# A change to a kernel

A Trainium2 kernel in raw Bass. Each change is traced through the code before it is run; then its result is given, and at the end why.

## The inputs

From the reference program:

~~~python
D_MODEL = 1024
BATCH = 1
SEQ = 256
DEPTH = 1
D_MIX = D_MODEL
D_CONV = D_MIX // 2
D_RET = D_MIX - D_CONV
N_RET_HEADS = 4
RET_HEAD_DIM = D_RET // N_RET_HEADS
CONV_WIDTH = 31
CHUNK = 128
D_FF = ((8 * D_MODEL // 3 + 255) // 256) * 256
D_PLE = 256
ROPE_BASE = 10000.0
EPS = 1e-6
D_IN = 2 * D_CONV + 4 * D_RET
DEPTH_2 = 2
GRID_W = 64
CTX_LEN = 256
N_MIXERS = 2
HEAD_DIM = 64
DA_HEADS = D_MODEL // (2 * HEAD_DIM)
NA_HEADS = D_MODEL // HEAD_DIM
NA_WIN_ROWS = 8
NA_WIN_COLS = 16
D_FF_2 = ((8 * D_MODEL + 3 * 256 - 1) // (3 * 256)) * 256
ROPE_THETA = 10000.0
Q_BLOCK = 128
_drawn_inputs = setup_inputs
def setup_inputs(seed=0):
    out = dict(first_inputs(seed))
    for name, value in second_inputs(seed + 1).items():
        if name != "x":
            out[name + "_2"] = value
    return out
def setup_inputs(seed=0):
    import zlib
    import numpy as np
    out = dict(_drawn_inputs(seed))
    spreads = {}
    factors = {'mix_pre_norm': 4.377,
     'conv_dw_b': 4.599,
     'conv_ln_w': 8.0,
     'conv_ln_b': 8.0,
     'mix_post_norm': 7.416,
     'ffn_pre_norm': 7.502,
     'ffn_post_norm': 8.0,
     'ple_post_norm': 8.0,
     'ada_b_2': 4.408,
     'norm_mix_2': 8.0,
     'norm_ffn_2': 5.067,
     'da_lambda_q1_2': 7.526,
     'da_lambda_k1_2': 8.0,
     'da_subln_2': 8.0,
     'na_rpb_2': 200.0,
     'norm_final_2': 23.274}
    for name, (base, spread) in spreads.items():
        noise = np.random.default_rng([zlib.crc32(name.encode()), seed]).standard_normal(out[name].shape)
        drawn = base * np.exp(spread * noise) if base else spread * noise
        out[name] = __import__('jax').numpy.asarray(drawn.astype(out[name].dtype))
    for name, factor in factors.items():
        out[name] = (out[name] * factor).astype(out[name].dtype)
    return out
~~~

## The kernel

This version passes the check below. Parts that the changes do not touch are left out, as marked.

~~~python
from contextlib import ExitStack
import numpy as np
import concourse.bass as bass
from concourse import mybir
F32 = mybir.dt.float32
F32R = mybir.dt.float32r
BF16 = mybir.dt.bfloat16
ALU = mybir.AluOpType
ACT = mybir.ActivationFunctionType
AX_X = mybir.AxisListType.X
P = 128
D = 1024
KT = D // P
SEQ = 256
NT = 2 * SEQ
# ... lines 16 to 19 left out
SLOTS = 4
# ... lines 21 to 50 left out
Q0, QP0 = 2 * PH["q0"].step0, PH["q0"].pair0
# ... lines 52 to 56 left out
def chunk_unit(n):
    j, m, half = n // CHUNK, n % CHUNK // 2, n % 2
    return Q0 + 8 * m + 2 * j + half
def set_of(w):
    return 1 if w >= WOVEN and w % 2 else 0
CTX_TILES = (range(0, 3), range(3, 6), range(6, KT))
XL_COUNT = {"m0": 6 * KT, "f0": 8 * KT, "m1": 10 * KT, "f1": 11 * KT}
SPREAD = ["pre1", "post1", "fpre1", "fpost1", "ple1", "m0", "f0", "m1", "f1", "final"]
SUMMED = {"post1": "out", "fpost1": "dn", "ple1": "pg", "f0": "wo0", "m1": "dn0", "f1": "wo1", "final": "dn1"}
NORMS = ["pre1", "c0", "post1", "fpre1", "fpost1", "ple1", "m0", "f0", "m1", "f1", "final"]
PCOLS = [("mix_pre", KT), ("mix_post", KT), ("ffn_pre", KT), ("ffn_post", KT), ("ple_post", KT), ("final", KT),
# ... lines 68 to 91 left out
def section(l, part):
    return KT * ([0, 1, 4, 2, 3, 5][part] if l == 0 else part)
# ... lines 94 to 106 left out
def build(nc, wall, wada, cond, xin, pin, par, tab, tab_ret, tab_rope, tab_mask, rpb, out):
    with ExitStack() as ctx:
        sems = {}
        def S(name):
            if name not in sems:
                sems[name] = ctx.enter_context(nc.semaphore(name))
            return sems[name]
# ... lines 114 to 119 left out
        def at(name, shape, offset, dt=F32):
            size = 4 * int(np.prod(shape[1:]))
            assert offset + size <= base + arena_bytes, (name, offset + size - base - arena_bytes)
            return nc.alloc_sbuf_tensor_at(name, shape, dt, offset=offset)
        def sb(name, shape, dt=F32):
            o = cursor[0]
            cursor[0] = (o + 4 * int(np.prod(shape[1:])) + 31) // 32 * 32
            return at(name, shape, o, dt)
        class Region:
            def __init__(self, offset, size):
                self.o, self.end = offset, offset + size
            def take(self, name, shape, dt=F32):
# ... lines 132 to 134 left out
                return at(name, shape, o, dt)
# ... lines 136 to 138 left out
        xh, xl = xhl[:, 0, :, :], xhl[:, 1, :, :]
# ... lines 140 to 149 left out
        mod = sb("mod", [P, 2, 48, 2])
        gsc = sb("gsc", [P, 2, 2, KT, 2])
        lam4 = sb("lam4", [P, 8])
        eps = sb("eps", [P, 1])
        idle = sb("idle", [P, 1])
        big_at = cursor[0]
        BIG = 4 * FT * NT * 2
        assert big_at + BIG <= base + arena_bytes, big_at + BIG - base - arena_bytes
# ... lines 158 to 164 stand in the diff
        sf = at("sf", [P, 2, 2, NT], y_at)
        sil = at("sil", [P, 2, NT], y_at)
        ft = at("ft", [P, 2, NT], y_at + 8 * NT)
        r = Region(big_at, BIG)
        u = r.take("u", [P, 16, SEQ])
        vb = r.take("vb", [P, 2, 512])
        up = r.take("up", [P, CONV_T, CONV_W - 1 + SEQ])
        cy = r.take("cy", [P, CONV_T, SEQ])
# ... lines 173 to 178 left out
        csb = at("csb", [P, 2, D], big_at + BIG - 8 * D)
        ada = at("ada", [P, ADA_SLOTS, D], big_at + BIG - 8 * D - 4 * D * ADA_SLOTS)
        ada_late = at("ada_late", [P, 2, D], y_at + 8 * D)
        spare = (prm_at + 4 * PAT["lam"][0] + 31) // 32 * 32
        unread = nc.alloc_sbuf_tensor_at("unread", [P, D], BF16, offset=spare)
        assert r.o <= big_at + BIG - 8 * D - 4 * D * ADA_SLOTS and spare + 2 * D <= base + arena_bytes
        mix = at("mix", [P, KT, SEQ], y_at)
        r = Region(big_at + 8 * FT * SEQ, BIG - 8 * FT * SEQ - 4 * D * (ADA_SLOTS + 2))
# ... lines 187 to 189 left out
        ppo = r.take("ppo", [P, KT, SEQ])
        r = Region(big_at, BIG)
# ... lines 192 to 197 left out
        qkl = at("qkl", [P, 2, 2, NT], qkl_at, F32R)
# ... lines 199 to 204 left out
        assert r.o <= big_at + BIG - 8 * D
        swh = at("sww", [P, KT, 2, SEQ], y_at)
        sww = swh[:].rearrange("p k m t -> p m k t")
        r = Region(big_at, BIG)
# ... lines 209 to 213 left out
        sm1 = at("sm1", [P, 4, 8], rstd_at)
        qks = r.take("qks", [P, 2, SEQ + NT], F32R)
        qksl = r.take("qksl", [P, 2, SEQ + NT], F32R)
        o1 = at("o1", [P, 2, D], y_at)
        e1 = at("e1", [P, 2, 2, 512], y_at + 8 * D)
        mask = at("mask", [P, SEQ], y_at + 12 * D)
        ps = ctx.enter_context(nc.psum_tensor("ps", [P, 8, 512], F32))
# ... lines 221 to 226 left out
        def sums(name):
            return rstd_ps if name == "c0" else sums_ps
# ... lines 229 to 234 left out
        def tile_bank(j, o, n, wide=False):
            return ps[:, j, o * SEQ:o * SEQ + SEQ] if n == SEQ and not wide else ps[:, 2 * j + o, 0:n]
        rope_ps = ps[:, 4, :].rearrange("p (a b) -> p a b", a=2)
        turned_ps = ps[:, 5, :].rearrange("p (a b) -> p a b", a=2)
        ret_ps = ps[:, 6:8, :]
        c0_acc = y[:, 4, SEQ:NT]
        sq_turned = at("sq_turned", [P, SEQ, KT], y_at)
# ... lines 242 to 247 stand in the diff
        def ada_slot(name, s):
            return ada_late[:, s, :] if name in ("gu0", "dn0") else ada[:, s, :]
        rstd_ps, sums_ps, acc_ps = ps[:, 4, :], ps[:, 7, 0:NT // P], ps[:, 7, SEQ:NT]
        conv_ps = ps[:, 6:8, :].rearrange("p a (b c) -> p (a b) c", b=2)
        def par_ap(name, a=0, n=None):
            o, w = PAT[name]
            n = w - a if n is None else n
            return prm[:, o + a:o + a + n]
        def run(eng, ph, body, peel=0):
# ... lines 257 to 259 left out
            elif ph.iters - peel == 1:
# ... lines 261 to 303 left out
        def _(sp):
# ... lines 305 to 321 left out
            def load_ada(name, i, s, moved=0):
# ... lines 323 to 327 left out
                if name == "gu0" and s == 0:
                    sp.wait_ge(S("xl_ready"), XL_COUNT["f0"])
# ... lines 330 to 432 left out
            for n in range(16):
# ... lines 434 to 437 left out
                if n == 0:
                    sp.wait_ge(S("xl_ready"), XL_COUNT["m1"] - KT)
                if n == 7:
                    sp.wait_ge(S("xl_ready"), XL_COUNT["m1"])
# ... lines 442 to 451 left out
        def _(pool):
# ... lines 453 to 466 left out
            def input_lows(src, xh0):
                for k in range(KT):
                    pool.wait_ge(S("xh_ready"), xh0 + k + 1)
                    nc.gpsimd.tensor_tensor(xl[:, k, 0:SEQ], src[:, k, 0:SEQ], xh[:, k, 0:SEQ].bitcast(F32), ALU.subtract)\
                        .then_inc(S("xl_ready"), 1)
# ... lines 472 to 520 left out
            for j in range(CHUNKS):
# ... lines 522 to 526 left out
                if j < CHUNKS - 1:
                    for u_ in range(Q0 + CHUNK * (j + 1) + 2, Q0 + CHUNK * (j + 2)):
                        low(u_, u_ % SLOTS)
            lows(Q0 + CHUNK * CHUNKS + 2, ends[1])
# ... lines 531 to 545 left out
        def _(act):
            def high(u_, n, slot):
                act.wait_ge(landed[slot], n * 16)
                act.wait_ge(units_done, u_ + 1)
                nc.scalar.activation(wh[:, slot, :, :], raw[:, slot, :, :], ACT.Copy).then_inc(hi_ready, 1)
            def high_step(ph, i, j):
                for half in range(2):
                    c = 2 * (ph.step0 + j + 1) + half
                    if isinstance(i, int) and c + 2 * ph.body * i >= UNITS:
                        return
                    high(i * (2 * ph.body) + c, i * (2 * ph.body // SLOTS) + (c // SLOTS + 1), c % SLOTS)
            def high_half(ph, i, j, half):
                c = 2 * (ph.step0 + j + 1) + half
                high(i * (2 * ph.body) + c, i * (2 * ph.body // SLOTS) + (c // SLOTS + 1), c % SLOTS)
            def second_step(ph):
                for half in range(2):
                    u_ = 2 * (ph.step0 + 1) + half
                    high(u_, u_ // SLOTS + 1, u_ % SLOTS)
            def stream_only(ph, peel=0):
                def body(i):
                    for j in range(ph.body):
                        high_step(ph, i, j)
                run(act, ph, body, peel)
            preloads = [0]
            def preload(func):
                if preloads[0]:
                    act.wait_ge(S("preloaded"), preloads[0])
                nc.scalar.activation(idle[:], eps[:], func).then_inc(S("preloaded"), 1)
                preloads[0] += 1
            def root(name, n, t0=0):
                act.wait_ge(S("sum_ready"), NORMS.index(name) + 1)
                nc.scalar.activation(rcol[:, t0 // P:n // P], sums(name)[:, t0 // P:n // P], ACT.Sqrt, scale=1.0 / D,
                                     bias=eps[:, 0:1]).then_inc(S("root_ready"), 1)
            def square_pair(ph, name, n, p, src=None):
# ... lines 580 to 586 left out
                elif n == NT and p == 3:
# ... lines 588 to 598 left out
            def stream_summed(ph, name, n, src=None):
                preload(ACT.Sqrt)
                for j in range(ph.steps):
                    if j or ph.name.replace("dn", "gu") not in JOINED:
                        high_step(ph, 0, j)
# ... lines 604 to 606 left out
                root(name, n)
            def norm(name, src, n, h_count=None, t0=0, between=None):
                preload(ACT.Sqrt)
                for k in range(KT):
                    if h_count is not None:
                        act.wait_ge(S("h_ready"), h_count + k + 1)
# ... lines 613 to 615 left out
                root(name, n, t0)
            def split(sem, count0, src, n, scale=None, between=None):
                for k in range(KT):
# ... lines 619 to 621 left out
                    nc.scalar.activation(xh[:, k, 0:n], src[:, k, 0:n], ACT.Copy,
                                         scale=1.0 if scale is None else scale[:, k:k + 1]).then_inc(S("xh_ready"), 1)
            def split_shifted(count0, l, shift, n):
                for k in range(KT):
                    act.wait_ge(S("xr_ready"), count0 + k + 1)
                    for c in range(n // SEQ):
                        t = slice(c * SEQ, c * SEQ + SEQ)
                        nc.scalar.activation(xh[:, k, t], y[:, k, t], ACT.Identity,
                                             bias=mod[:, l, section(l, shift) + k, c:c + 1]).then_inc(S("xh_ready"), 1)
# ... lines 631 to 637 stand in the diff
            preload(ACT.Sqrt)
            def high_tiles(tiles):
                for k in tiles:
                    act.wait_ge(S("xr_ready"), k + 1)
                    nc.scalar.activation(xh[:, k, 0:SEQ], raw_tile(k), ACT.Copy).then_inc(S("xh_ready"), 1)
            def square_tiles(tiles):
                for k in tiles:
                    act.wait_ge(S(f"x_in{k // HALF}"), 16)
                    nc.scalar.activation(sq_turned[:, :, k], h[:, k, 0:SEQ], ACT.Square).then_inc(S("sq_ready"), 1)
            high_tiles(range(HALF))
            high(0, 1, 0)
# ... lines 649 to 651 left out
            high(1, 1, 1)
            square_tiles(range(HALF, KT))
            high(2, 1, 2)
            high(3, 1, 3)
            high(4, 2, 0)
            high(5, 2, 1)
            root("pre1", SEQ)
            preload(ACT.Sigmoid)
            act.wait_ge(S("rstd_ready"), 1)
            nc.scalar.activation(rstd[:], rstd_ps[:, 0:SEQ], ACT.Copy).then_inc(S("rstd_kept"), 1)
# ... lines 662 to 670 left out
            for i in range(2):
                if i:
                    high_step(PH["in_u"], i, 0)
                act.wait_ge(S("gate_scaled"), i + 1)
                take(PH["in_u"], i, 0, u[:, 2 * i:2 * i + 2, :], pair_banks(0, SEQ), ACT.Sigmoid)
                if i:
                    high_step(PH["in_u"], i, 1)
            act.wait_ge(S("lam_dot"), 1)
            nc.scalar.activation(lam4[:, 2:4], lam4[:, 0:2], ACT.Exp).then_inc(S("lam_exp"), 1)
            def take_qkg(i):
# ... lines 681 to 686 left out
                for j in range(2):
                    high_step(PH["in_f"], i, j)
# ... lines 689 to 694 left out
            for j in range(2):
                ph = PH["in_v"]
                high_step(ph, 0, j)
# ... lines 698 to 711 left out
            preload(ACT.Sqrt)
# ... lines 713 to 721 left out
            nc.scalar.activation(ssq[:], ssq[:], ACT.Sqrt, scale=1.0 / P, bias=eps[:, 0:1]).then_inc(S("ret_root"), 1)
            act.wait_ge(S("ln_sum"), 2)
            nc.scalar.activation(rcol[:, 0:2], ln_sums, ACT.Sqrt, scale=1.0 / 512, bias=eps[:, 0:1])\
                .then_inc(S("ln_root"), 1)
            preload(ACT.Silu)
            for c in range(CONV_T, KT):
                act.wait_ge(S("mix_ret"), c // 2 - 1)
                nc.scalar.activation(xh[:, c, 0:SEQ], mix[:, c, :], ACT.Copy).then_inc(S("xh_ready"), 1)
            act.wait_ge(S("ln_scaled"), 1)
            for c in range(CONV_T):
                nc.scalar.activation(mix[:, c, :], cy[:, c, :], ACT.Silu, scale=par_ap("ln_w", c, 1),
                                     bias=par_ap("ln_b", c, 1)).then_inc(S("mix_conv"), 1)
                act.wait_ge(S("mix_conv"), c + 1)
                nc.scalar.activation(xh[:, c, 0:SEQ], mix[:, c, :], ACT.Copy).then_inc(S("xh_ready"), 1)
            act.dma_start(ptf[:], pin).then_inc(S("p_in"), 16)
            high_step(PH["out"], 0, 1)
# ... lines 738 to 744 left out
            high_step(PH["out"], 0, 2)
            preload(ACT.Sqrt)
            square_pair(PH["out"], "post1", SEQ, 2)
            high_step(PH["out"], 0, 3)
            high(PP0 + 2, (PP0 + 2) // SLOTS + 1, (PP0 + 2) % SLOTS)
            square_pair(PH["out"], "post1", SEQ, 3)
            root("c0", NT, SEQ)
            high(PP0 + 3, (PP0 + 3) // SLOTS + 1, (PP0 + 3) % SLOTS)
            root("post1", SEQ)
            def take_pp(pair):
# ... lines 755 to 758 left out
                nc.scalar.activation(ppo[:, 2 * pair:2 * pair + 2, :],
# ... lines 760 to 765 left out
            def gate_up(ph, n, f0):
                def body(i, ahead=0):
                    for j in range(2):
                        split = ph.name in JOINED
                        if j >= ahead and not split:
                            high_step(ph, i, j)
                        pair_done(act, ph, i, j)
                        act.wait_ge(S("f_lo"), i * 2 + (f0 + j + 1))
                        if split:
                            nc.scalar.activation(sf[:, :, j, SEQ:NT], ps[:, 2 * j:2 * j + 2, SEQ:NT], ACT.Copy)\
                                .then_inc(S(f"small_{ph.name}"), 1)
                            high_half(ph, i, j + 1, 0)
# ... lines 778 to 783 left out
                        if split:
                            high_half(ph, i, j + 1, 1)
                if ph.name == "gu1":
                    second_step(ph)
                if ph.name != "gu0":
                    preload(ACT.Silu)
# ... lines 790 to 792 left out
            gate_up(PH["gu"], SEQ, 0)
            stream_summed(PH["dn"], "fpost1", SEQ)
            second_step(PH["pg"])
            split("h_ready", KT, h, SEQ)
            ph = PH["pg"]
            preload(ACT.Sigmoid)
            for p in range(4):
                if p:
# ... lines 801 to 816 stand in the diff
                    norm("m0", h, SEQ, 2 * KT)
                split_part((3 + 2 * l) * KT, l, 0, range(KT), y[:, :, 0:SEQ])
                if l == 0:
                    preload(ACT.Exp)
                    for u_ in range(Q0 + AHEAD, Q0 + CHUNK + 2):
                        high(u_, u_ // SLOTS + 1, u_ % SLOTS)
                else:
                    high_step(PH["q1"], 0, 0)
                    for k in range(KT):
                        split_part(6 * KT, 1, 1, (k,), y[:, :, SEQ:NT])
                        if k in (2, 3):
                            u_ = 2 * PH["q1"].step0 + 2 + k
                            high(u_, u_ // SLOTS + 1, u_ % SLOTS)
                    for j in range(2, PH["q1"].steps):
                        high_step(PH["q1"], 0, j)
                    for name in ("k1", "v1"):
                        stream_only(PH[name])
                    preload(ACT.Exp)
                if l == 0:
# ... lines 836 to 862 left out
                    def out_root(b):
                        act.wait_ge(S("osq_done"), 2 + 16 * (b + 1))
                        part = ort[:, :, 4 * b:4 * b + 4]
                        nc.scalar.activation(part, part, ACT.Sqrt, scale=1.0 / P, bias=eps[:, 0:1]).then_inc(S("da_root"), 1)
                    def out_high(b, t):
                        act.wait_ge(S("o_t"), 4 * b + t + 1)
                        nc.scalar.activation(xh[:, 4 * b:4 * b + 4, t * P:t * P + P],
                                             ps[:, 4 + t, :].rearrange("p (a b) -> p a b", a=4), ACT.Copy,
                                             scale=par_ap("subln")).then_inc(S("oh_ready"), 1)
                    for w in range(WOVEN):
# ... lines 873 to 877 left out
                        for u_ in range(Q0 + CHUNK + 2 + w + (w > 15), Q0 + CHUNK + 3 + w + (15 <= w < 17)):
                            high(u_, u_ // SLOTS + 1, u_ % SLOTS)
                        if w == 14:
                            out_root(0)
                            preload(ACT.Exp)
                    for w in range(WOVEN, ATT0 + 4):
# ... lines 884 to 891 left out
                        if w == ATT0 - 1:
                            preload(ACT.Sqrt)
# ... lines 894 to 899 left out
                else:
# ... lines 901 to 906 left out
                    def out_high(b):
                        for t in range(2):
                            act.wait_ge(S("no_t"), 2 * b + t + 1)
                            nc.scalar.activation(xh[:, 4 * b:4 * b + 4, t * P:t * P + P].rearrange("p a (r c) -> p a r c", c=64),
# ... lines 911 to 939 left out
        def _(pe):
# ... lines 941 to 1094 left out
            def gates_and_values(ph):
                for u_ in range(2 * ph.steps):
# ... lines 1097 to 1100 left out
                    for o in range(2):
                        c, bank = slice(o * P, o * P + P), tile_bank(pair % 2, o, SEQ)
                        for kk in range(HALF):
                            k = HALF * half + kk
                            if u_ < 2 and o == 0:
                                pe.wait_ge(S("xl_ready"), k + 1)
# ... lines 1107 to 1174 left out
            def first_pairs():
                ph = PH["out"]
                for n, (half, j) in enumerate(((1, 0), (1, 1), (0, 0), (0, 1))):
# ... lines 1178 to 1180 left out
                    for o in range(2):
                        c = slice(o * P, o * P + P)
                        for kk in range(HALF):
                            k = HALF * half + kk
                            if o == 0 and j == 0:
                                pe.wait_ge(S("xl_ready"), KT + HALF * (1 - half) + kk + 1)
                            mm = three(tile_bank(j, o, SEQ), wh[:, slot, kk, c], wl[:, slot, kk, c],
                                       xh[:, k, 0:SEQ], xl[:, k, 0:SEQ], half == 1 and kk == 0 and o == 0,
# ... lines 1189 to 1217 left out
            features(PH["gu"], SEQ, fresh=("xl_ready", 2 * KT, 1))
            features(PH["dn"], SEQ, fh[SEQ], fl[SEQ], FT, fresh=("f_lo", 2, 1))
            norm_sum("fpost1", SEQ, waiting=(8, 3, 24))
            features(PH["pg"], SEQ, fresh=("xl_ready", 3 * KT, 1))
            def project_half(n, part, c):
                pair, half, slot = n // 2, n % 2, (Q0 + n) % SLOTS
                bank, cols = 2 - 2 * (pair % 2) + part, slice(c * SEQ, c * SEQ + SEQ)
                if c and part == 0:
                    pe.wait_ge(lo_ready, Q0 + n + 1 + SLOTS)
                for kk in range(HALF):
                    k = HALF * half + kk
                    if pair == 0 and part == 0:
                        pe.wait_ge(S("xl_ready"), XL_COUNT["m0"] - KT - (KT if c else 0) + k + 1)
                    o = slice(part * P, part * P + P)
                    mm = three(ps[:, bank, cols], wh[:, slot, kk, o], wl[:, slot, kk, o], xh[:, k, cols], xl[:, k, cols],
                               c == 1 and k == 0, k == KT - 1)
                return mm
            def context_ahead(*groups):
                for g in groups:
                    if g == 4:
                        pe.wait_ge(bank_free, PH["pg"].pair0 + 4 + 2)
                    project_half(g // 2, g % 2, 1)
            context_ahead(0)
            norm_sum("ple1", SEQ, waiting=(lambda: context_ahead(1), lambda: context_ahead(2), lambda: context_ahead(3)))
            for l in range(2):
                n = NT if l == 0 else SEQ
                if l == 0:
                    norm_sum("m0", SEQ, waiting=(0, lambda: context_ahead(6), lambda: context_ahead(7)),
                             beside=lambda k: context_ahead(*{0: (4,), 2: (5,)}.get(k, ())))
                else:
                    norm_sum("m1", NT, waiting=(6, 3, 12))
                if l == 1:
                    features(PH["q1"], n, fresh=("xl_ready", XL_COUNT["m1"] - 2 * KT, 1), wide=True)
                    pe.wait_ge(S("xl_ready"), XL_COUNT["m1"])
                    features(PH["k1"], NT)
                if l == 0:
                    def project(n, part):
                        pair, m, half = n // 2, n % CHUNK // 2, n % 2
                        slot, b = (Q0 + n) % SLOTS, 2 - 2 * (pair % 2)
                        if part == 0:
                            if half == 0:
                                pe.wait_ge(bank_free, QP0 + pair + 1)
                            pe.wait_ge(lo_ready, Q0 + n + 1 + SLOTS)
                        if m < 2:
                            c = slice(part * P, part * P + P)
                            for kk in range(HALF):
                                k = HALF * half + kk
                                mm = three(ps[:, b + part, :], wh[:, slot, kk, c], wl[:, slot, kk, c], xh[:, k, :], xl[:, k, :],
                                           k == 0, k == KT - 1)
                        else:
                            for t in range(2 * part, 2 * part + 2):
                                o = ps[:, b + part, (t % 2) * 256:(t % 2) * 256 + 256]
                                for kk in range(HALF):
                                    k = HALF * half + kk
                                    xa, xb = xh[:, k, t * P:t * P + P], xl[:, k, t * P:t * P + P]
# ... lines 1273 to 1279 left out
                    def reuse(w, sem, each):
                        if w == WOVEN + 1:
                            pe.wait_ge(bank_free, PH["wo0"].pair0 + 2)
                        elif w:
                            pe.wait_ge(S(sem), each * (w if w <= WOVEN else w - 1))
                    def scores(w):
# ... lines 1286 to 1291 left out
                        for queries, keys, to in blocks:
                            for term, (q_, k_) in enumerate(((qkh, qkh), (qkh, qkl), (qkl, qkh))):
                                for m in range(2):
                                    rows = slice(64 * m, 64 * m + 64)
                                    mm = nc.tensor.matmul(ps[:, b + m, to], q_[rows, hh, 0, queries], k_[rows, hh, 1, keys],
# ... lines 1297 to 1414 left out
                features(PH[f"gu{l}"], n, fresh=("xl_ready", XL_COUNT[f"f{l}"] - n // SEQ * KT, n // SEQ))
# ... lines 1416 to 1418 left out
        def _(dve):
# ... lines 1420 to 1436 left out
            def scale_in(src, n, gain):
                def scaled(k):
                    V.tensor_tensor(y[:, k, 0:n], src[:, k, 0:n], rstd_ps[:, 0:n], ALU.mult).then_inc(S("xr_ready"), 1)
                def low(k):
                    xh_count[0] += 1
                    dve.wait_ge(S("xh_ready"), xh_count[0])
                    V.scalar_tensor_tensor(xl[:, k, 0:n], y[:, k, 0:n], gain[:, k:k + 1], xh[:, k, 0:n].bitcast(F32),
                                           ALU.mult, ALU.subtract).then_inc(S("xl_ready"), 1)
                lagged(scaled, low, 4)
            def modulate(l, w, n):
                parts = [slice(c * SEQ, c * SEQ + SEQ) for c in range(n // SEQ)]
                def scaled(k):
                    for c, t in enumerate(parts):
                        ins = V.scalar_tensor_tensor(y[:, k, t], h[:, k, t], gsc[:, l, w, k, c:c + 1], rstd_ps[:, t],
                                                     ALU.mult, ALU.mult)
                    ins.then_inc(S("xr_ready"), 1)
                def low(k):
                    for c, t in enumerate(parts):
                        xh_count[0] += 1
                        dve.wait_ge(S("xh_ready"), xh_count[0])
                        V.scalar_tensor_tensor(xl[:, k, t], y[:, k, t], mod[:, l, section(l, 3 * w) + k, c:c + 1],
                                               xh[:, k, t].bitcast(F32), ALU.add, ALU.subtract).then_inc(S("xl_ready"), 1)
                lagged(scaled, low, 2)
            def modulate_part(l, c, tiles, lows, to):
                t = slice(c * SEQ, c * SEQ + SEQ)
# ... lines 1462 to 1475 stand in the diff
                if name not in ADA_WOVEN:
                    return
                per, slots, a0, _ = ADA_WOVEN[name]
                late = name in ("gu0", "dn0")
                dve.wait_ge(S("cond_psum"), 4 if late else 2)
                both = csb_late if late else csb_ps
                for s in range(per * j, per * j + per) if rows is None else rows:
# ... lines 1483 to 1494 left out
            def modulation(l, parts, gains):
                last_row = l * ADA_UNITS + max(section(l, part) for part in parts) + KT
                dve.wait_ge(ada_used, last_row + ADA_SLOTS)
                for part in parts:
                    rows = mod[:, l, section(l, part):section(l, part) + KT, :]
                    ins = V.tensor_tensor(rows, rows, par_ap("ada_b", l * ADA_UNITS + KT * part, KT).unsqueeze(2)
                                          .to_broadcast([P, KT, 2]), ALU.add)
                    if part == parts[-1]:
                        link(ins)
                for w, name in enumerate(("n_mix", "n_ffn")):
                    if 1 + 3 * w in parts:
                        o = section(l, 1 + 3 * w)
                        V.scalar_tensor_tensor(gsc[:, l, w, :, :], mod[:, l, o:o + KT, :], 1.0,
                                               par_ap(name, l * KT, KT).unsqueeze(2).to_broadcast([P, KT, 2]),
                                               ALU.add, ALU.mult).then_inc(S("gsc_ready"), 1)
                dve.wait_ge(S("gsc_ready"), gains)
            def low_tile(src, n, k):
                xh_count[0] += 1
                dve.wait_ge(S("xh_ready"), xh_count[0])
                V.tensor_tensor(xl[:, k, 0:n], src[:, k, 0:n], xh[:, k, 0:n].bitcast(F32), ALU.subtract)\
                    .then_inc(S("xl_ready"), 1)
# ... lines 1516 to 1529 stand in the diff
                dve.wait_ge(S("sq_new"), 8 * list(SUMMED).index(name) + 2 * p + 2)
                if n == NT:
                    if p:
                        link(V.tensor_tensor(acc, acc, new[:, 0, :], ALU.add))
                        V.tensor_tensor(acc, acc, new[:, 1, :], ALU.add).then_inc(S("acc_ready"), 1)
                        dve.wait_ge(S("acc_ready"), 3 * list(SUMMED).index(name) + p + 1)
                    else:
                        V.tensor_tensor(acc, new[:, 0, :], new[:, 1, :], ALU.add).then_inc(S("acc_ready"), 1)
                        dve.wait_ge(S("acc_ready"), 3 * list(SUMMED).index(name) + 1)
                    return
                if p:
                    link(V.tensor_tensor(acc_ps, new[:, 0, :], acc_ps, ALU.add))
                else:
                    link(V.tensor_copy(acc_ps, new[:, 0, :]))
                if p < 2:
                    V.tensor_tensor(acc_ps, new[:, 1, :], acc_ps, ALU.add).then_inc(S("acc_ready"), 1)
                else:
                    V.tensor_tensor(acc, new[:, 1, :], acc_ps, ALU.add).then_inc(S("acc_ready"), 1)
# ... lines 1548 to 1584 left out
            def take_gated(ph, n, l, w, norm):
                for p in range(4):
# ... lines 1587 to 1590 left out
                    for o in range(2):
                        k = 2 * p + o
                        for c in range(n // SEQ):
                            t = slice(c * SEQ, c * SEQ + SEQ)
                            row = section(l, 2 + 3 * w) + k
                            ins = V.scalar_tensor_tensor(h[:, k, t], tile_bank(p % 2, o, n)[:, t], mod[:, l, row, c:c + 1],
                                                         h[:, k, t], ALU.mult, ALU.add)
# ... lines 1598 to 1600 left out
            def gate_up(ph, n, f0):
                def body(i):
                    for j in range(2):
# ... lines 1604 to 1608 left out
                        if ph.name in JOINED:
                            dve.wait_ge(S(f"small_{ph.name}"), i * 2 + (j + 1))
                            V.tensor_tensor(pair_banks(j, n, True), pair_banks(j, n, True), sf[:, :, j, SEQ:NT], ALU.add)\
# ... lines 1612 to 1621 left out
            def scaled_tile(k):
                if k % HALF == 0:
                    dve.wait_ge(S(f"x_in{k // HALF}"), 16)
                if k >= HALF:
                    dve.wait_ge(S("xl_ready"), k - HALF + 1)
                V.tensor_scalar(raw_tile(k), h[:, k, 0:SEQ], par_ap("mix_pre", k, 1), None, ALU.mult).then_inc(S("xr_ready"), 1)
            def low_scaled(k):
# ... lines 1629 to 1631 left out
                V.tensor_tensor(xl[:, k, 0:SEQ], raw_tile(k), xh[:, k, 0:SEQ].bitcast(F32), ALU.subtract)\
                    .then_inc(S("xl_ready"), 1)
            dve.wait_ge(S("gain_in"), 16)
            lagged(scaled_tile, low_scaled, 2)
            for half in range(2):
                dve.wait_ge(S("sq_ready"), HALF * half + HALF)
                V.tensor_reduce(pre_acc[half], sq_turned[:, :, HALF * half:HALF * half + HALF], AX_X, ALU.add).then_inc(S("pre_squares"), 1)
            dve.wait_ge(S("prm_in"), 16)
            dve.wait_ge(S("xl_ready"), KT)
# ... lines 1641 to 1646 left out
            V.tensor_reduce(lam4[:, 0:2], y[:, 0:2, 0:64], AX_X, ALU.add).then_inc(S("lam_dot"), 1)
# ... lines 1648 to 1660 left out
            def taps(i, t0, t1):
                done = 2 * CONV_W * i
                def tap(t, t_):
                    for c in (2 * i, 2 * i + 1):
                        dve.wait_ge(S("conv_tap"), t * 2 + (2 * t_ + done + c % 2 - 1))
                        V.scalar_tensor_tensor(conv_ps[:, c, :], up[:, c, bass.ds(t + t_, SEQ)],
                                               prm[:, bass.ds(t + (t_ + cw0 + c * CONV_W), 1)],
                                               conv_ps[:, c, :], ALU.mult, ALU.add).then_inc(S("conv_tap"), 1)
# ... lines 1669 to 1673 left out
            for i in range(2):
# ... lines 1675 to 1678 left out
                for c in (2 * i, 2 * i + 1):
                    V.tensor_scalar(conv_ps[:, c, :], up[:, c, 0:SEQ], par_ap("conv_w", c * CONV_W, 1), par_ap("conv_b", c, 1),
                                    ALU.mult, ALU.add).then_inc(S("conv_tap"), 1)
# ... lines 1682 to 1690 left out
                for c in (2 * i, 2 * i + 1):
                    dve.wait_ge(S("conv_tap"), 2 * CONV_W * i + 2 * last + c % 2 - 1)
                    V.scalar_tensor_tensor(cy[:, c, :], up[:, c, last:last + SEQ], par_ap("conv_w", c * CONV_W + last, 1),
                                           conv_ps[:, c, :], ALU.mult, ALU.add).then_inc(S("conv_tap"), 1)
# ... lines 1695 to 1697 left out
            for n_, c in enumerate((0, 4, 2, 6)):
# ... lines 1699 to 1703 left out
                V.tensor_tensor(at_u, turned_ps, sw[:, tiles, :], ALU.add).then_inc(S("ret_roped"), 1)
# ... lines 1705 to 1710 left out
            for c in range(CONV_T):
                ins = V.scalar_tensor_tensor(cy[:, c, :], ps[:, 3, 0:SEQ], -1.0 / 512, cy[:, c, :], ALU.mult, ALU.add)
            ins.then_inc(S("dev_ready"), 1)
            for t in range(2):
                dve.wait_ge(S("ret_sq"), t + 1)
                V.tensor_reduce(ssq[:, RET_H * t:RET_H * t + RET_H], on[:, t, :, :], AX_X, ALU.add).then_inc(S("ret_ssq"), 1)
# ... lines 1717 to 1737 left out
            link(V.tensor_scalar(lam4[:, 5:6], lam4[:, 4:5], -LAM_INIT, None, ALU.add))
# ... lines 1739 to 1741 left out
            V.tensor_reduce(c0_acc, sq[:, :, SEQ:NT].rearrange("p k t -> p t k"), AX_X, ALU.add).then_inc(S("c0_squares"), 1)
# ... lines 1743 to 1745 left out
            add_normed(y, par_ap("mix_post"))
            recip("fpre1", SEQ)
            for k in range(KT):
                V.scalar_tensor_tensor(y[:, k, 0:SEQ], h[:, k, 0:SEQ], par_ap("ffn_pre", k, 1), rstd_ps[:, 0:SEQ],
                                       ALU.mult, ALU.mult).then_inc(S("xr_ready"), 1)
            xh_count[0] += KT
            gate_up(PH["gu"], SEQ, 0)
            take_summed(PH["dn"], y, "fpost1")
            modulation(0, (0, 1), 1)
            recip("fpost1", SEQ)
            add_normed(y, par_ap("ffn_post"))
            xh_count[0] += KT
            dve.wait_ge(S("pp_taken"), 4)
            for p in range(4):
                if p:
                    add_squares("ple1", SEQ, p - 1)
# ... lines 1762 to 1771 stand in the diff
                    modulation(1, range(6), 4)
                recip(f"m{l}", NT if l else SEQ)
                modulate_part(l, 0, range(KT), [None, None] + list(range(KT)), y[:, :, 0:SEQ])
                if l == 0:
                    def take_pair(pair):
                        j, m, b = pair // 3, pair % 3, 2 - 2 * (pair % 2)
                        dve.wait_ge(units_done, Q0 + 2 * pair + 2 + SLOTS)
# ... lines 1779 to 1797 left out
                    def combine(w):
# ... lines 1799 to 1805 left out
                        for t in range(tiles):
                            c = slice(0, 512) if k3 < 2 else slice(t * 256, t * 256 + 256)
                            ins = V.scalar_tensor_tensor(e2[:, q, 0, c], e2[:, q, 1, c], sm[:, r6, 9 + 2 * t:10 + 2 * t],
                                                         e2[:, q, 0, c], ALU.mult, ALU.add)
# ... lines 1810 to 1829 left out
                    def out_low(b):
                        for t in range(4):
                            dve.wait_ge(S("oh_ready"), 4 * b + t + 1)
                            x_ = (slice(None), slice(4 * b, 4 * b + 4), slice(t * P, t * P + P))
                            V.scalar_tensor_tensor(xl[x_], ps[:, 4 + t, :].rearrange("p (a b) -> p a b", a=4),
                                                   par_ap("subln"), xh[x_].bitcast(F32), ALU.mult, ALU.subtract)\
# ... lines 1836 to 1846 left out
                    for w in range(WOVEN, ATT0 + 5):
# ... lines 1848 to 1852 left out
                        elif w <= ATT0:
# ... lines 1854 to 1863 left out
                else:
                    def take_query(p):
                        pair_done(dve, PH["q1"], 0, p)
                        src = pair_banks(p % 2, SEQ, True).rearrange("p a (r c) -> p a r c", c=64)[:, :, :, ::-1]
                        to = q1[:, 2 * p:2 * p + 2, :].rearrange("p a (r c) -> p a r c", c=64)
                        V.tensor_scalar(to, src, 0.125, None, ALU.mult).then_inc(bank_free, 1)
                    modulate_part(1, 1, range(0, 5), [None, None] + list(range(0, 3)), y[:, :, SEQ:NT])
                    take_query(0)
                    modulate_part(1, 1, range(5, KT), range(3, KT), y[:, :, SEQ:NT])
# ... lines 1873 to 1877 left out
                    for t in range(2):
                        V.tensor_tensor(bias[:, t, :, :], bias[:, t, :, :], mask[:].unsqueeze(1).to_broadcast([P, NA_H, SEQ]),
                                        ALU.add).then_inc(S("masked"), 1)
# ... lines 1881 to 1935 left out
    both = np.stack([g.reshape(D, FT, P), u.reshape(D, FT, P)], axis=2)
# ... lines 1937 to 2018 left out
~~~

## The check

Each version is built for the chip and then run in the instruction-level simulator with its race detector on. The run must end, and the outputs must be finite and agree with the reference within bounds. A version can fail by a data race, a semaphore race, a deadlock, NaN or inf, wrong values, a read of memory that it has not written, or a refusal by the build. The simulator fills memory that was never written with NaN and refuses most reads of bytes that still belong to an earlier tile.

## Change 1, to the kernel above

~~~diff
--- before.py
+++ after.py
@@ -158,7 +158,6 @@
         prm_at = (big_at + BIG + 31) // 32 * 32
         prm = at("prm", [P, NPAR], prm_at)
         sq = at("sq", [P, KT, NT], xs_at)
-        yc = at("yc", [P, KT, SEQ], big_at)
         fh = {SEQ: at("fh1", [P, FT, SEQ], big_at, F32R), NT: at("fh2", [P, FT, NT], big_at, F32R)}
         fl = {SEQ: at("fl1", [P, FT, SEQ], big_at + 4 * FT * SEQ, F32R),
               NT: at("fl2", [P, FT, NT], big_at + 4 * FT * NT, F32R)}
@@ -242,6 +241,8 @@
         pre_acc = (y[:, 5, SEQ:NT], y[:, 6, SEQ:NT])
         def raw_tile(k):
             return ps[:, (2, 3, 5, 6)[k % HALF], 0:SEQ]
+        def ring(k):
+            return ps[:, 5 + k % 4 // 2, k % 2 * SEQ:k % 2 * SEQ + SEQ]
         ln_sums, ln_ps = ps[:, 5, 0:2], ps[:, 2, 0:SEQ]
         csb_ps = (ps[:, 2:4, :], ps[:, 5:7, :])
         csb_late = (ps[:, 4:6, :], ps[:, 6:8, :])
@@ -631,7 +632,7 @@
             def split_part(count0, l, c, tiles, src):
                 for k in tiles:
                     act.wait_ge(S("xr_ready"), count0 + k + 1)
-                    nc.scalar.activation(xh[:, k, c * SEQ:c * SEQ + SEQ], src[:, k, :], ACT.Identity,
+                    nc.scalar.activation(xh[:, k, c * SEQ:c * SEQ + SEQ], src(k) if callable(src) else src[:, k, :], ACT.Identity,
                                          bias=mod[:, l, section(l, 0) + k, c:c + 1]).then_inc(S("xh_ready"), 1)
             act.sem_inc(S("ne_ready"), 4)
             act.wait_ge(S("consts"), 2)
@@ -801,16 +802,19 @@
                     square_pair(ph, "ple1", SEQ, p - 1, ppo)
                 pair_done(act, ph, 0, p)
                 nc.scalar.activation(pair_banks(p % 2, SEQ), pair_banks(p % 2, SEQ), ACT.Sigmoid).then_inc(S("sigm_ready"), 1)
+                if p < 2:
+                    high_step(ph, 0, p + 1)
+                elif p == 2:
+                    high_half(ph, 0, 3, 1)
                 if p < 3:
-                    high_step(ph, 0, p + 1)
-                else:
-                    high(Q0 + 2, (Q0 + 2) // SLOTS + 1, (Q0 + 2) % SLOTS)
-                if p < 3:
-                    split_part(2 * KT, 0, 1, CTX_TILES[p], yc)
+                    split_part(2 * KT, 0, 1, CTX_TILES[p], ring)
+                if p == 1:
+                    high_half(ph, 0, 3, 0)
+            preload(ACT.Sqrt)
             square_pair(ph, "ple1", SEQ, 3, ppo)
-            preload(ACT.Sqrt)
+            high(Q0 + 2, (Q0 + 2) // SLOTS + 1, (Q0 + 2) % SLOTS)
+            root("ple1", SEQ)
             high(Q0 + 3, (Q0 + 3) // SLOTS + 1, (Q0 + 3) % SLOTS)
-            root("ple1", SEQ)
             act.dma_start(rope[:], tab_rope).then_inc(S("rope_in"), 16)
             for l in range(2):
                 if l == 0:
@@ -1462,14 +1466,16 @@
                 tiles, lows = list(tiles), list(lows)
                 for n_ in range(max(len(tiles), len(lows))):
                     for k in tiles[n_:n_ + 1]:
-                        V.scalar_tensor_tensor(to[:, k, :], h[:, k, t], gsc[:, l, 0, k, c:c + 1], rstd_ps[:, t],
+                        if callable(to) and k >= 4:
+                            dve.wait_ge(S("xl_ready"), 4 * KT + k - 4 + 1)
+                        V.scalar_tensor_tensor(to(k) if callable(to) else to[:, k, :], h[:, k, t], gsc[:, l, 0, k, c:c + 1], rstd_ps[:, t],
                                                ALU.mult, ALU.mult).then_inc(S("xr_ready"), 1)
                     for k in lows[n_:n_ + 1]:
                         if k is None:
                             continue
                         xh_count[0] += 1
                         dve.wait_ge(S("xh_ready"), xh_count[0])
-                        V.scalar_tensor_tensor(xl[:, k, t], to[:, k, :], mod[:, l, section(l, 0) + k, c:c + 1],
+                        V.scalar_tensor_tensor(xl[:, k, t], to(k) if callable(to) else to[:, k, :], mod[:, l, section(l, 0) + k, c:c + 1],
                                                xh[:, k, t].bitcast(F32), ALU.add, ALU.subtract).then_inc(S("xl_ready"), 1)
             mod_flat = mod[:].rearrange("p l t c -> p (l t) c")
             def condition(name, i, j, rows=None):
@@ -1516,14 +1522,16 @@
             def low_of(src, n):
                 for k in range(KT):
                     low_tile(src, n, k)
-            def add_normed(src, gain):
+            def add_normed(src, gain, to=None):
                 def scaled(k):
-                    V.scalar_tensor_tensor(src[:, k, 0:SEQ], src[:, k, 0:SEQ], gain[:, k:k + 1], rstd_ps[:, 0:SEQ],
+                    if to and k >= 4:
+                        dve.wait_ge(S("h_ready"), 2 * KT + k - 4 + 1)
+                    V.scalar_tensor_tensor(to(k) if to else src[:, k, 0:SEQ], src[:, k, 0:SEQ], gain[:, k:k + 1], rstd_ps[:, 0:SEQ],
                                            ALU.mult, ALU.mult).then_inc(S("post_scaled"), 1)
                 def add(k):
                     post[0] += 1
                     dve.wait_ge(S("post_scaled"), post[0])
-                    V.tensor_tensor(h[:, k, 0:SEQ], h[:, k, 0:SEQ], src[:, k, 0:SEQ], ALU.add).then_inc(S("h_ready"), 1)
+                    V.tensor_tensor(h[:, k, 0:SEQ], h[:, k, 0:SEQ], to(k) if to else src[:, k, 0:SEQ], ALU.add).then_inc(S("h_ready"), 1)
                 lagged(scaled, add, 1)
             def add_squares(name, n, p):
                 new, acc = square_sums(name, n)
@@ -1762,10 +1770,9 @@
                 dve.wait_ge(S("sigm_ready"), p + 1)
                 V.tensor_tensor(ppo[:, 2 * p:2 * p + 2, :], ppo[:, 2 * p:2 * p + 2, :], pair_banks(p % 2, SEQ), ALU.mult)\
                     .then_inc(bank_free, 1)
-                modulate_part(0, 1, CTX_TILES[p] if p < 3 else (), {1: CTX_TILES[0], 3: CTX_TILES[1]}.get(p, ()), yc)
-            modulate_part(0, 1, (), CTX_TILES[2], yc)
+                modulate_part(0, 1, CTX_TILES[p] if p < 3 else (), CTX_TILES[p - 1] if p else (), ring)
             recip("ple1", SEQ)
-            add_normed(ppo, par_ap("ple_post"))
+            add_normed(ppo, par_ap("ple_post"), ring)
             for l in range(2):
                 n = NT if l == 0 else SEQ
                 if l:
~~~

### Trace

1. Inventory, in diff order.
- `yc` (SBUF, `big_at`) is removed.
- `ring(k)` is added: PSUM bank `5 + k % 4 // 2`, column half `k % 2`.
- `split_part` accepts a callable source (ScalarE, `xr_ready`, `xh_ready`).
- The ScalarE pg loop moves the highs of units Q0 and Q0+1, the Sqrt preload, the high of Q0+2 and `root("ple1")`.
- `modulate_part` accepts a callable `to` and adds a wait on `xl_ready`.
- `add_normed` gets `to`, with a wait on `h_ready`.
- The pg loop on VectorE uses `ring`, with lows of `CTX_TILES[p - 1]`. `add_normed(ppo, ...)` now goes through `ring`.

2. Ring addresses. Tiles 0 and 1 fill bank 5, columns 0:256 and 256:512. Tiles 2 and 3 fill bank 6 the same way. Tiles 4..7 repeat this. Each tile is 256 fp32, 1 KiB, so two exactly fill a 2 KiB bank. No bounds problem arises.

3. Operand legality. The scaled step reads `h` (SBUF) and `rstd_ps` (PSUM) and writes fp32 to PSUM. The low step reads the ring (PSUM) and `xh` (SBUF). `add` reads `h` and the ring. Each has at most one PSUM tensor input, so the Trainium skill's PSUM rule holds. GpSimd is given no ring operand.

4. Is the constant in `4 * KT + k - 4 + 1` right? PE waits, for c=1 and pair 0, on `XL_COUNT["m0"] - KT - KT + k + 1` = 4·KT + k + 1. Context low k therefore brings `xl_ready` to 32+k+1. Tile 4 waits for 33, which is low 0. The count agrees.

5. Does any tile wait for a low issued after it? p=0: tiles 0, 1, 2. p=1: tile 3, low 0, tile 4 (wait 33, low 0), low 1, tile 5 (34, low 1), low 2. p=2: tile 6 (35, low 2), low 3, tile 7 (36, low 3), low 4, low 5. p=3: lows 6, 7. Every awaited low stands earlier on the queue. Each low waits for its `xh_ready`, so ScalarE has also finished with the old slot.

6. Cross waits with ScalarE. VectorE p=1 low 0 needs split 0, which ScalarE issues in its p=0 trip. ScalarE's p=1 split of 3, 4, 5 needs `xr_ready` 20..22; tile 5 needs low 1, and that needs split 1 from p=0. At p=2, split 7 needs tile 7, which needs low 3, thus split 3 from p=1. No cycle forms here.

7. Weight highs. The old order was steps 2, 3, then Q0 and Q0+1 at p=2, and Q0+2 at p=3. Now p=0 gives step 2, p=1 gives step 3 and then `high_half(ph, 0, 3, 0)` = Q0, p=2 gives Q0+1, and Q0+2 and Q0+3 follow the loop. Order on `hi_ready` is kept, with none lost. Q0 waits for `units_done` Q0+1, meaning the unit four back, pg's unit 4. PE's unit 4 needs step 2's high (p=0) and pair 0's bank, freed by VectorE's p=0 multiply. It can finish. Q0+1 needs unit 5, complete once `pair_done` 2 has passed.

8. Can `root("ple1")` before the high of Q0+3 lock? Its sum follows at most `context_ahead(0..3)`, which uses n = 0 and 1 only, hence units Q0 and Q0+1, both raised in the loop. Groups 4..7 come under m0, later. Moving `preload(ACT.Sqrt)` before Square is harmless to values: the compiler places a table load wherever a function needs one.

9. `add_normed` with the ring. `h_ready` stands at 16 after post1 and fpost1, consistent with `norm("m0", h, SEQ, 2 * KT)`. Scaled 4 waits for 17, which is add 0, issued earlier under lag 1. Scaled 0..3 overwrite slots last read by lows 4..7. `recip("ple1")` presumably ends only behind PE's context waits on `xl_ready` up to 40. That chain passes through the lows, though the inside of `recip` is left out.

10. Are banks 5 and 6 otherwise live in pg? The pg tiles sit in banks 0 and 1 and context pair 0 in 2 and 3; `rstd_ps` is bank 4 and the sums are in 7. `csb_ps` holds 2:4 and 5:7, but context products already overwrite its banks 2 and 3 here, and the late copy is separate. Its reload line is left out. No byte overlap is visible.

11. Are the engines ever in one bank together? The Trainium skill's PSUM page says any two different engines on the same bank and quadrant at once collide, ScalarE with VectorE included, even at disjoint columns and even read against read; guarding must be by bank. All tiles span 128 partitions, so quadrants never separate them. At p=0 VectorE does:
   `V.scalar_tensor_tensor(to(k) ...).then_inc(S("xr_ready"), 1)` for k=0 in bank 5, then k=1, also bank 5, with no wait between. ScalarE's split 0 waits only for `xr_ready` 17 and reads bank 5. Nothing orders that read against the write of tile 1. The two highs before the split may delay it, but they do not synchronise with tile 1.

12. Middle trips, where the delay does not hide it. At p=1 ScalarE runs two highs (about 1.0 µs each by the skill's ACTIVATE cost), then splits 3, 4, 5. VectorE runs a multiply (about 0.7 µs), then six ops of about 0.4 µs: tile 3, low 0, tile 4, low 1, tile 5, low 2. Split 4 reads bank 5 from roughly 2.6 µs; tile 5 writes bank 5 at roughly 2.4 to 2.8. The intervals touch. At p=2 there is now only one high before the splits, about 1.0 µs: split 6 reads bank 6 near 1.2 to 1.5 µs, while low 3 reads bank 6 and tile 7 then writes it. Split 6 waits for `xr_ready` 23 alone, so tile 7's write remains unordered with it.

13. Does a wait close this? The added wait of tile 7 is `xl_ready` 36, low 3, which depends on split 3, not split 6. Tile 5's wait is low 1, not split 4. The waits guard the same slot four back, not its bank neighbour. By contrast `raw_tile` spreads four tiles over banks 2, 3, 5, 6, one per bank, and `out_high` reads one bank per t. The old `yc` lay in SBUF, where this hazard did not exist.

14. In `add_normed` the ring is written and read by VectorE alone, so that use has no such partner.

15. Weighing: counts, slot reuse, operand rules and the weight stream all close. The fault that remains is an unordered ScalarE read beside a VectorE access in bank 5 or 6, present from the first context tiles and likely to overlap in time at p=1 and p=2. The forecast is a PSUM bank conflict reported as a race. The doubt is whether the timing or the detector's granularity lets it through.

Verdict before the run: it fails with a data race (chance of passing: 30 in 100).

### Result

The version failed with a data race.

~~~text
PsumBankConflict: PSUM bank conflict (core 0): Activation READ(ps) and the earlier DVE WRITE(ps) both use PSUM bank 5, partitions 0-31, and nothing orders them: the earlier instruction is DVE instruction #386 and engine Activation is only synchronized with DVE instructions through #385.
Prior Instruction I-9651 : DVE TensorScalarPtr out=[dt.float32@ps_set+2816:[[4096, 128], [1, 256]]] in=[dt.float32@h_49_set+768:[[4096, 128], [1, 256]], dt.float32@gsc_60_set+3:[[64, 128], [1, 1]], dt.float32@ps_set+2304:[[4096, 128], [1, 256]]] op0=AluOpType.mult reverse0=False op1=AluOpType.mult reverse1=False apply_transpose=False is_tensor_scalar_addr=False is_scalar_tensor_tensor=True is_tensor_tensor_scan=False negate_second_output=False  update:S[xr_ready]++1
Current Instruction I-1965 : ACT Activation wait:S[xr_ready]>=17 out=[dt.float32r@xhl_50_set+256:[[8192, 128], [1, 256]]] in=[dt.float32@ps_set+2560:[[4096, 128], [1, 256]], dt.float32@mod_59_set+1:[[192, 128], [1, 1]], 1, 0] func=ActivationFunctionType.Identity  update:S[xh_ready]++1
~~~

## Trying a fix

Step 11 found this: Activation at ps+2560 is split 0 reading bank 5 after `xr_ready` 17; DVE #386 at ps+2816 is tile 1's write there. One ring tile per bank, with waits and lows two tiles back, orders every partner.

~~~diff
--- before.py
+++ after.py
@@ -243,5 +243,5 @@
             return ps[:, (2, 3, 5, 6)[k % HALF], 0:SEQ]
         def ring(k):
-            return ps[:, 5 + k % 4 // 2, k % 2 * SEQ:k % 2 * SEQ + SEQ]
+            return ps[:, 5 + k % 2, 0:SEQ]
         ln_sums, ln_ps = ps[:, 5, 0:2], ps[:, 2, 0:SEQ]
         csb_ps = (ps[:, 2:4, :], ps[:, 5:7, :])
@@ -1467,6 +1467,6 @@
                 for n_ in range(max(len(tiles), len(lows))):
                     for k in tiles[n_:n_ + 1]:
-                        if callable(to) and k >= 4:
-                            dve.wait_ge(S("xl_ready"), 4 * KT + k - 4 + 1)
+                        if callable(to) and k >= 2:
+                            dve.wait_ge(S("xl_ready"), 4 * KT + k - 2 + 1)
                         V.scalar_tensor_tensor(to(k) if callable(to) else to[:, k, :], h[:, k, t], gsc[:, l, 0, k, c:c + 1], rstd_ps[:, t],
                                                ALU.mult, ALU.mult).then_inc(S("xr_ready"), 1)
@@ -1525,6 +1525,6 @@
             def add_normed(src, gain, to=None):
                 def scaled(k):
-                    if to and k >= 4:
-                        dve.wait_ge(S("h_ready"), 2 * KT + k - 4 + 1)
+                    if to and k >= 2:
+                        dve.wait_ge(S("h_ready"), 2 * KT + k - 2 + 1)
                     V.scalar_tensor_tensor(to(k) if to else src[:, k, 0:SEQ], src[:, k, 0:SEQ], gain[:, k:k + 1], rstd_ps[:, 0:SEQ],
                                            ALU.mult, ALU.mult).then_inc(S("post_scaled"), 1)
@@ -1771,5 +1771,6 @@
                 V.tensor_tensor(ppo[:, 2 * p:2 * p + 2, :], ppo[:, 2 * p:2 * p + 2, :], pair_banks(p % 2, SEQ), ALU.mult)\
                     .then_inc(bank_free, 1)
-                modulate_part(0, 1, CTX_TILES[p] if p < 3 else (), CTX_TILES[p - 1] if p else (), ring)
+                modulate_part(0, 1, CTX_TILES[p] if p < 3 else (),
+                              [k - 1 if k else None for k in CTX_TILES[p]] if p < 3 else (KT - 1,), ring)
             recip("ple1", SEQ)
             add_normed(ppo, par_ap("ple_post"), ring)
~~~

Tile k rewrites its bank only after low k-2, which waited for split k-2, and split k waits for tile k, so both engines alternate in each bank. The lows run None,0,1; 2,3,4; 5,6; 7, so no awaited low stands later, and each awaited split is in the same or an earlier trip. Lows 0 and 1 now fall at p=0, a small risk of an unseen reader of `xl`. Left-out uses of banks 5 and 6 remain the main doubt. Chance of passing: 83 in 100.

The patched version passed the check.

The pass bears out that one tile per bank, with each reuse held behind the low two back, removes the conflict; the patched version was not run on a chip. It cures the fault and keeps the ring in PSUM. It gives up the four-tile window, so tile 2 now waits for split 0 and low 0. `add_normed`, which VectorE runs alone, gets the tighter wait only because it shares `ring`. No hunk was tested alone.

## Why change 1 failed

The deciding rule is the message's and that of the Trainium skill's PSUM page: accesses by two engines to one bank and quadrant must be ordered, whatever the columns. The bytes here are disjoint, so a wait per tile is not enough. Before the change `yc` lay in SBUF, where this rule does not apply.

A chip would be exposed: the page measures a collision error and wrong read data when such accesses overlap in time. Whether they do here was not run.

The trace in hindsight. Step 11 decided it, naming the very pair of accesses. Step 13 rightly showed that the new waits guard only the slot four back. Steps 4 to 6 hold on the recount: 33 to 36, 40 for the last low, and 20 to 22 agree with the code. Step 12's times rest on estimates and were not needed, since the message rests on missing order. Steps 8, 9 and 10 lean in part on left-out lines: the sums, `recip` and the reload. The result settles step 15's doubt: the check goes by bank and asks for order, not for overlap in time. Step 14 holds too: VectorE alone uses the ring in `add_normed`. The patched version changes step 5's schedule: lows 0 and 1 move to p=0, lows 3 and 4 to p=1 and low 6 to p=2, and every awaited low still stands earlier on the queue.

To carry over. When a buffer that two engines access moves from SBUF into PSUM, check each per-tile wait against every access to the same bank and 32-partition quadrant, not only the same bytes: where two tiles lie there, one engine's access to one tile and the other engine's access to its neighbour need an order, reads against reads included.
